# A change to a kernel

A Trainium2 kernel in raw Bass. Each change is traced through the code before it is run; then its result is given, and at the end why.

## The inputs

From the reference program:

~~~python
D_MODEL = 1024
BATCH = 1
SEQ = 1024
DEPTH = 1
GRID_W = 64
CTX_LEN = 256
EPS = 1e-6
DA_HEADS = 4
DA_D = 64
DA_DV = 2 * DA_D
ROPE_AXIS_DIM = DA_D // 2
ROPE_THETA = 10000.0
Q_BLOCK = 128
GDN_HEADS = 4
GDN_DK = 128
GDN_DV = 128
CONV_K = 3
CHUNK = 64
N_EXPERTS = 16
EXPERT_FF = 1024
CAP_FACTOR = 2
DA_QK = DA_HEADS * 2 * DA_D
DA_V = DA_HEADS * DA_DV
GDN_QK = GDN_HEADS * GDN_DK
GDN_V = GDN_HEADS * GDN_DV
GDN_QKV = 2 * GDN_QK + GDN_V
GDN_AB = 2 * 2 * GDN_HEADS
D_MIX = DA_V + GDN_V
IN_SPLIT_POINTS = (DA_QK, 2 * DA_QK, 2 * DA_QK + DA_V, 2 * DA_QK + DA_V + GDN_QKV, 2 * DA_QK + DA_V + GDN_QKV + GDN_V)
IN_COLS = 2 * DA_QK + DA_V + GDN_QKV + GDN_V + GDN_AB
SSM_WIDTH = D_MODEL // 2
SSM_GROUP = 16
SSM_GROUPS = SSM_WIDTH // SSM_GROUP
SSM_STATE = 64
N_HEADS = 8
HEAD_DIM = 64
ATTN_WIDTH = N_HEADS * HEAD_DIM
KV_DIM = HEAD_DIM
IDX_HEADS = 4
IDX_DIM = 64
INDEX_TOPK = 256
N_BRANCH = 2
D_FF = -(-8 * D_MODEL // (3 * 256)) * 256
RMS_EPS = 1e-6
DT_MIN = 1e-3
def setup_inputs(seed=0):
    out = dict(first_inputs(seed))
    for name, value in second_inputs(seed + 1).items():
        if name != "x":
            out[name + "_2"] = value
    return out
def setup_inputs(seed=0):
    import zlib
    import numpy as np
    out = dict(_drawn_inputs(seed))
    spreads = {}
    factors = {'b_mod': 3.756,
     'norm1_g': 3.579,
     'gdn_norm_g': 4.614,
     'lam_q1': 6.201,
     'lam_k1': 2.882,
     'lam_q2': 8.0,
     'lam_k2': 5.76,
     'da_subln_g': 4.333,
     'norm2_g': 4.183,
     'norm1_g_2': 5.786,
     'A_re_2': 64.0,
     'A_im_2': 33.184,
     'log_dt_2': 35.656,
     'B_re_2': 47.48,
     'B_im_2': 47.736,
     'C_re_2': 45.928,
     'C_im_2': 47.12,
     'b_glu_2': 48.995,
     'q_norm_g_2': 8.0,
     'k_norm_g_2': 8.0,
     'idx_k_norm_g_2': 8.0,
     'norm2_g_2': 3.576}
    for name, (base, spread) in spreads.items():
        noise = np.random.default_rng([zlib.crc32(name.encode()), seed]).standard_normal(out[name].shape)
        drawn = base * np.exp(spread * noise) if base else spread * noise
        out[name] = jnp.asarray(drawn.astype(out[name].dtype))
    for name, factor in factors.items():
        out[name] = (out[name] * factor).astype(out[name].dtype)
    return out
~~~

## The kernel

This version passes the check below. Parts that the changes do not touch are left out, as marked.

~~~python
from contextlib import ExitStack
import numpy as np
import concourse.bass as bass
from concourse import mybir
F32 = mybir.dt.float32
U32 = mybir.dt.uint32
I32 = mybir.dt.int32
I32 = mybir.dt.int32
ALU = mybir.AluOpType
ACT = mybir.ActivationFunctionType
AX = mybir.AxisListType.X
P = 128
D = 1024
KD = D // P
L = 1024
LC = 256
LA = LC + L
TC, TL, TA = LC // P, L // P, LA // P
# ... lines 19 to 23 left out
SG, SP, SN = 32, 16, 64
CH = 8
# ... lines 26 to 57 left out
class Arena:
    def __init__(self, tensor, words):
        self.tensor, self.words, self.used = tensor, words, {}
    def take(self, name, *shape, high=False):
        n = int(np.prod(shape))
        if high:
            at = self.words - n
            for a, b in sorted(self.used.values(), reverse=True):
                if b <= at:
                    break
                at = min(at, a - n)
        else:
            at = 0
            for a, b in sorted(self.used.values()):
                if at + n <= a:
                    break
                at = max(at, b)
        assert at >= 0 and at + n <= self.words, f"{name}: {at + n} of {self.words} words"
        assert name not in self.used, name
        self.used[name] = (at, at + n)
        v = self.tensor[:, at:at + n]
        if len(shape) > 1:
            axes = [f"a{i}" for i in range(len(shape))]
            v = v.rearrange(f"p ({' '.join(axes)}) -> p {' '.join(axes)}", **dict(zip(axes[:-1], shape)))
        return v
    def give(self, *names):
        for name in names:
            del self.used[name]
class Steps:
    def __init__(self, eng, sem, base=0):
        self.eng, self.sem, self.n = eng, sem, base
# ... lines 89 to 98 left out
def stage_entry(e):
    nc, A, ps = e.nc, e.arena, e.ps
# ... lines 101 to 108 left out
    junk, junk2 = A.take("junk", D), A.take("junk2", D)
    ss = A.take("ss", TA)
# ... lines 111 to 114 left out
    s_w, s_x = [e.sem(f"en_w{i}") for i in range(4)], [e.sem(f"en_x{i}") for i in range(TA)]
# ... lines 116 to 118 left out
    bank = lambda t, half: (5 + 2 * t + half) % 8
    s_w3 = e.sem("en_w3b")
    e.s_damm = e.keep_sem("dap_mm")
    with nc.Block() as block:
# ... lines 123 to 149 left out
        def _(pe):
            pe.wait_ge(s_silu, 1)
            def turned(t):
                pe.wait_ge(s_xn, t + 1)
                if t == 1:
                    pe.wait_ge(s_row, 1)
                elif t == 3:
                    pe.wait_ge(s_mod, 1)
                elif t >= 4:
                    pe.wait_ge(s_eva, t - 3)
                    pe.wait_ge(s_evd, t - 3)
                for k in range(KD):
                    last = nc.tensor.transpose(ps[:, bank(t, k // 4), (k % 4) * P:(k % 4 + 1) * P], xa[:, t, k * P:(k + 1) * P], e.ident)
                last.then_inc(s_tr, 1)
# ... lines 164 to 188 left out
        def _(act):
# ... lines 190 to 201 left out
            def root(t):
                act.wait_ge(s_rs, t + 1)
                nc.scalar.activation(ss[:, t:t + 1], ss[:, t:t + 1], ACT.Sqrt).then_inc(s_rt, 1)
# ... lines 205 to 259 left out
def stage_da_project(e):
    nc, A = e.nc, e.arena
# ... lines 262 to 284 left out
    first = {c: min(i for i, t in enumerate(tasks) if t[1] == c) for c in range(3)}
# ... lines 286 to 289 left out
    with nc.Block() as block:
# ... lines 291 to 311 left out
        def _(pe):
# ... lines 313 to 317 left out
            done = 0
# ... lines 319 to 401 left out
def stage_da(e):
    nc, A, ps = e.nc, e.arena, e.ps
# ... lines 404 to 408 left out
    o, ss, lamv, sub = e.o_da, e.ss_da, e.lamv, e.sub
# ... lines 410 to 425 left out
    with nc.Block() as block:
# ... lines 427 to 440 left out
        def _(pe):
# ... lines 442 to 453 left out
            def turn(i, g):
                if g == 0:
                    pe.wait_ge(s_comb, i + 1)
                    if i:
                        pe.wait_ge(s_aT, 2 * i)
                elif g == 1:
                    pe.wait_ge(s_aT0, i + 1)
                else:
                    pe.wait_ge(s_aT, 2 * i + 1)
                for j in GROUPS[g]:
                    ins = nc.tensor.transpose(ps[:, 6, (j % 4) * P:(j % 4 + 1) * P], pr[:, i % SLOTS, 0, j * P:(j + 1) * P], e.ident)
                ins.then_inc(s_tr, 1)
# ... lines 466 to 487 left out
        def _(act):
# ... lines 489 to 501 left out
            def squares(i):
                t, h = steps[i]
                act.wait_ge(s_o, i + 1)
                if i >= 2:
                    act.wait_ge(s_sq, i - 1)
                nc.scalar.activation(sq[:, i % 2], o[:, t, h * P:(h + 1) * P], ACT.Square, accum_out=ss[:, t, h:h + 1]).then_inc(s_sq, 1)
# ... lines 508 to 561 left out
def stage_gdn_project(e):
    nc, A = e.nc, e.arena
# ... lines 564 to 585 left out
    V = lambda b, sh: (xc[:, b, sh:sh + LC], xc[:, b, LC + 2 + sh:LC + 2 + sh + L])
# ... lines 587 to 591 left out
    o, ss, sub = e.o_da, e.ss_da, e.sub
# ... lines 593 to 600 left out
    first = lambda m, r: r == (0 if m >= GH else 1)
# ... lines 602 to 605 left out
    with nc.Block() as block:
# ... lines 607 to 627 left out
        def _(pe):
# ... lines 629 to 646 left out
            def logits(t):
                if t == 0:
                    pe.wait_ge(s_abw, 16)
                for k in range(KD):
                    ins = nc.tensor.matmul(e.ps[:, 4, 16 * t:16 * t + 16], e.hT[:, k, t * P:(t + 1) * P], wab[:, k], start=(k == 0), stop=(k == KD - 1))
                ins.then_inc(s_ab, 1)
# ... lines 653 to 657 left out
            def rows():
# ... lines 659 to 703 left out
        def _(act):
# ... lines 705 to 717 left out
            def root(i):
                n = ranges[norms[i][1]][1]
                act.wait_ge(s_ss, i + 1)
                if i >= NI:
                    act.wait_ge(s_nrm, i - NI + 1)
                nc.scalar.activation(inv[:, i % NI, 0:n], e.ps[:, 6 + i % 2, 0:n], ACT.Sqrt, bias=e.eps[:, 0:1]).then_inc(s_ln, 1)
# ... lines 724 to 845 left out
def stage_gdn(e):
    nc, A, ps = e.nc, e.arena, e.ps
    Y = A.take("f_Y", 2, TA, GH, P)
# ... lines 849 to 864 left out
    S = A.take("f_state", 2, 2, GH, P)
# ... lines 866 to 870 left out
    e.w_o = A.tensor[:, A.words - KD * D:A.words].rearrange("p (k n) -> p k n", n=D)
    e.s_wo = e.keep_sem("or_wo")
# ... lines 873 to 875 left out
    blk_d, inv_d, invt_d = (nc.dram_tensor(f"gd_{n}", (3, P, 1024), F32).ap() for n in ("blk", "inv", "invt"))
# ... lines 877 to 879 left out
    bank = lambda i: ps[:, i, :].rearrange("p (h n) -> p h n", h=GH)
# ... lines 881 to 892 left out
    turned, kt_tr = e.sem("gd_turned"), both("kttr")
# ... lines 894 to 906 left out
    with nc.Block() as block:
        @block.sync
        def _(sp):
# ... lines 910 to 948 left out
            def inverses_in(g):
                lo, hi = groups[g]
                sp.wait_ge(inv_st[g], 32)
                for d in range(2):
                    straight, turn = (inv_d, invt_d) if d == 0 else (invt_d, inv_d)
# ... lines 954 to 1175 left out
        def _(act):
# ... lines 1177 to 1203 left out
            def gate_out(g):
# ... lines 1205 to 1207 left out
                nc.scalar.activation(go[:, g % 2], ps[:, 6 + g % 2, :], ACT.Copy).then_inc(gate_ev, 1)
# ... lines 1209 to 1223 left out
            for s in range(TA):
# ... lines 1225 to 1228 left out
                for d in range(2):
                    act.wait_ge(u_mm[d], s + 1)
                    nc.scalar.activation(U[:, d], bank(d), ACT.Copy).then_inc(u_in[d], 1)
# ... lines 1232 to 1240 left out
                if lat and s in firsts[0]:
                    for d in range(2):
                        act.wait_ge(o_mm[d], s - TC + 1)
                        nc.scalar.activation(og(chunk[d][s] - TC), bank(2 + d), ACT.Copy).then_inc(o_ev[d], 1)
# ... lines 1245 to 1250 left out
        def _(dve):
            TT = nc.vector.tensor_tensor
            step, pst = Steps(dve, own), Steps(dve, pstep)
            def turn(g):
                lo, hi = groups[g]
                if g >= 1:
                    dve.wait_ge(blk_st[g - 1], 128)
                dve.wait_ge(nb, 2 * hi)
                for b in range(4):
                    ins = nc.vector.transpose(TB[q32(b), 0:GH * (hi - lo)].rearrange("p u c -> p (u c)"),
                                              Y[q32(b), 1, lo:hi, :, q32(b)].rearrange("p s h c -> p (s h) c"))
                ins.then_inc(turned, 1)
# ... lines 1263 to 1282 left out
            for n, (d, s, c) in enumerate(unit):
                dve.wait_ge(dec, n + 1)
                dve.wait_ge(kk_mm, n + 1)
                nc.vector.scalar_tensor_tensor(out=Y[:, d, s], in0=bank(4 + n % 2), scalar=-1.0, in1=GR[:, n % 4],
                                               op0=ALU.mult, op1=ALU.mult).then_inc(nb, 1)
                if (n + 1) % 8 == 0:
                    turn(n // 8)
# ... lines 1290 to 1294 left out
            turn(2)
# ... lines 1296 to 1306 left out
            for s in range(TA):
                lat = s >= TC
                for d in range(2):
                    c = chunk[d][s]
                    dve.wait_ge(r_mm[d], s + 1)
                    TT(KT[:, eg_slot(s, d)], e.gvt[:, c].rearrange("p (h n) -> p h n", h=GH), bank(d), ALU.subtract).then_inc(r_in[d], 1)
# ... lines 1313 to 1333 left out
    A.give("f_rows", "f_bk0", "f_bk1", "f_bt", "f_tb", "f_tmp", "f_ptmp", "f_xta", "f_xtb", "f_go", "f_eg", "f_kt", "f_kd", "f_u", "f_state", "f_gs", "f_p5", "f_p6",
           "g_small", "gqT", "gkT", "gvt")
def stage_gdn_out(e):
    nc, A = e.nc, e.arena
    e.catB = A.take("catB", GH, L)
    gate = A.take("gate", GH, L)
    gn = A.take("gdn_norm", 1)
    e.rows, e.g2 = A.take("rows", 4, D), A.take("norm2", D)
    e.w_r, e.s_wr = A.take("w_r", KD, NE), e.keep_sem("or_wr")
    A.take("w_o", KD, D, high=True)
    assert A.used["w_o"][1] == A.words
    e.s_rows2, e.s_g2 = e.keep_sem("go_rows"), e.keep_sem("go_g2")
    sq = A.take("gsq", 2, GH * GD)
    ss = A.take("gss", TL, GH)
    s_in, s_gate, s_sq, s_ss, s_rt, s_own, s_y, s_tr, s_silu, s_ev = (
        e.sem(f"go_{n}") for n in ("in", "gate", "sq", "ss", "rt", "own", "y", "tr", "silu", "ev"))
    h4 = lambda v: v.rearrange("p (h n) -> p h n", h=GH)
    with nc.Block() as block:
        @block.sync
        def _(sp):
            sp.dma_start(gate, e.gate_dram.rearrange("h p n -> p h n")).then_inc(s_gate, 16)
            with nc.allow_non_contiguous_dma("gain by channel"):
                sp.dma_start(gn, e.in_["gdn_norm_g"][0].rearrange("(p a) -> p a", a=1)).then_inc(s_in, 16)
            sp.dma_start(e.w_o[:, 4:], e.in_["w_out"][0].rearrange("(k p) n -> p k n", p=P)[:, 4:]).then_inc(e.s_wo, 16)
            for i in range(2):
                sp.wait_ge(e.s_rowst[i], 64)
            sp.dma_start(e.rows, e.rows_dram.partition_broadcast(P)).then_inc(e.s_rows2, 16)
            sp.dma_start(e.g2, broadcast_rows(e.in_["norm2_g"][0])).then_inc(e.s_g2, 16)
            sp.dma_start(e.w_r, e.in_["w_router"][0].rearrange("(k p) n -> p k n", p=P)).then_inc(e.s_wr, 16)
        @block.scalar
        def _(act):
# ... lines 1365 to 1371 left out
            for h in range(GH):
                nc.scalar.activation(gate[:, h], gate[:, h], ACT.Silu).then_inc(s_silu, 1)
        @block.vector
        def _(dve):
# ... lines 1376 to 1386 left out
            def gated(t):
                dve.wait_ge(s_tr, t + 1)
                tok = slice(t * P, (t + 1) * P)
                nc.vector.scalar_tensor_tensor(out=e.catB[:, :, tok], in0=h4(e.ps[:, 4 + t % 4, :]), scalar=gn[:, 0:1], in1=gate[:, :, tok],
# ... lines 1391 to 1399 left out
        def _(pe):
            def turn(t):
                pe.wait_ge(s_y, t + 1)
                if t >= 4:
                    pe.wait_ge(s_ev, t - 3)
                for h in range(GH):
                    ins = nc.tensor.transpose(e.ps[:, 4 + t % 4, h * P:(h + 1) * P], e.og(t)[:, h * P:(h + 1) * P], e.ident)
                ins.then_inc(s_tr, 1)
            def first_half(t, j):
                for k in range(4):
                    nc.tensor.matmul(e.ps[:, 2 * t + j, :], e.catA[:, k, t * P:(t + 1) * P], e.w_o[:, k, j * 512:(j + 1) * 512], start=(k == 0), stop=(k == 3))
            pe.wait_ge(e.s_wo, 16)
# ... lines 1412 to 1414 left out
            turn(0)
            turn(1)
            first_half(1, 1)
            for t in range(2, TL):
                turn(t)
    A.give("gate", "gdn_norm", "gsq", "gss", "f_Y")
def stage_out_router(e):
    nc, A, ps = e.nc, e.arena, e.ps
    e.affT = A.take("affT", L // 2, high=True)
    x1 = A.take("x1", TL, D)
    w = e.w_o
    xr = A.take("x_ring", 2, D)
    wr, s_w = e.w_r, e.s_wr
    h2 = A.take("h2", 2, D)
    h2T = A.take("h2T", 2, KD, P)
    junk = A.take("junk", D)
# ... lines 1431 to 1442 stand in the diff
        @block.sync
        def _(sp):
            for t in range(TL):
                if t >= 2:
                    sp.wait_ge(s_x1, 2 * (t - 1))
                sp.dma_start(xr[:, t % 2], e.in_["x"][0, t * P:(t + 1) * P, :]).then_inc(s_x[t % 2], 16)
        @block.gpsimd
        def _(pool):
            pool.wait_ge(e.s_rows2, 16)
            pool.wait_ge(e.s_g2, 16)
            nc.gpsimd.tensor_tensor(e.rows[:, 2], e.rows[:, 2], e.g2, ALU.mult).then_inc(s_gain, 1)
            for t in range(TL + 1):
                if t < TL:
                    pool.wait_ge(s_x1, 2 * (t + 1))
                    pool.dma_start(e.x_dram[t * P:(t + 1) * P, :], x1[:, t]).then_inc(s_xst, 16)
                if t:
                    pool.wait_ge(s_h2, t)
                    pool.dma_start(e.h_dram[(t - 1) * P:t * P, :], h2[:, (t - 1) % 2]).then_inc(s_hst[(t - 1) % 2], 16)
# ... lines 1461 to 1464 left out
        def _(pe):
            def turn(t):
                pe.wait_ge(s_h2, t + 1)
                if t:
                    pe.wait_ge(s_hT, t)
                for k in range(KD):
                    ins = nc.tensor.transpose(ps[:, 4 + k // 4, (k % 4) * P:(k % 4 + 1) * P], h2[:, t % 2, k * P:(k + 1) * P], e.ident)
                ins.then_inc(s_tr, 1)
            def logits(t):
                pe.wait_ge(s_hT, t + 1)
                if t == 0:
                    pe.wait_ge(s_w, 16)
# ... lines 1477 to 1495 stand in the diff
            for q in range(4):
                ins = nc.tensor.transpose(ps[0:2 * NE, 7, q * P:(q + 1) * P], pr[:, 2 * q:2 * q + 2].rearrange("p a n -> p (a n)"), e.ident)
            ins.then_inc(s_at, 1)
        @block.scalar
        def _(act):
            def squares(t):
                act.wait_ge(s_x1, 2 * (t + 1))
                if t:
                    act.wait_ge(s_sq, t)
                nc.scalar.activation(junk, x1[:, t], ACT.Square, accum_out=ss[:, t:t + 1]).then_inc(s_sq, 1)
            def root(t):
                act.wait_ge(s_var, t + 1)
                nc.scalar.activation(ss[:, t:t + 1], ss[:, t:t + 1], ACT.Sqrt).then_inc(s_rt, 1)
            def turned(t):
                act.wait_ge(s_tr, t + 1)
# ... lines 1511 to 1521 stand in the diff
        @block.vector
        def _(dve):
            step = Steps(dve, s_own)
            def residual(t):
                if t == 0:
                    dve.wait_ge(e.s_rows2, 16)
                for j in range(2):
                    c = slice(512 * j, 512 * j + 512)
                    dve.wait_ge(s_mm, 2 * t + j + 1)
                    nc.vector.tensor_tensor(x1[:, t, c], ps[:, 2 * (t % 2) + j, :], e.rows[:, 0, c], ALU.mult).then_inc(s_x1a, 1)
                    dve.wait_ge(s_x1a, 2 * t + j + 1)
                    if j == 0:
                        dve.wait_ge(s_x[t % 2], 16 * (t // 2 + 1))
                    nc.vector.tensor_tensor(x1[:, t, c], x1[:, t, c], xr[:, t % 2, c], ALU.add).then_inc(s_x1, 1)
            def spread(t):
                v = ss[:, t:t + 1]
                dve.wait_ge(s_sq, t + 1)
                step(nc.vector.tensor_scalar(v, v, 1.0 / D, EPS, ALU.mult, ALU.add))
                nc.vector.reciprocal(v, v).then_inc(s_var, 1)
            def modulated(t):
                b = t % 2
                dve.wait_ge(s_rt, t + 1)
                if t == 0:
                    dve.wait_ge(s_gain, 1)
                if t >= 2:
                    dve.wait_ge(s_hst[b], 16 * (t // 2))
# ... lines 1548 to 1557 stand in the diff
            step(nc.vector.tensor_reduce(sm[:, 0], lg, AX, ALU.max))
            nc.vector.tensor_tensor(pr, lg, all_(sm[:, 0]), ALU.subtract).then_inc(s_mx, 1)
            dve.wait_ge(s_ex, 1)
            step(nc.vector.tensor_reduce(sm[:, 1], pr, AX, ALU.add))
            step(nc.vector.reciprocal(sm[:, 2], sm[:, 1]))
# ... lines 1563 to 1569 stand in the diff
    e.gateT, e.idxT = A.take("gateT", NE), A.take("idxT", NE)
    H = 2 * NE
    names = ("gate", "up", "down")
    e.W = {n: A.take("w_" + n, 2, 4, FF) for n in names}
    val = A.take("val", CAP)
    idx = A.take("idx", CAP)
    idf = A.take("idxf", CAP)
    back = A.take("back", 2, CAP)
    both = A.take("both", 4, NE)
    s_max, s_idx, s_rep, s_f, s_tr, s_own = (e.sem(f"ch_{n}") for n in ("max", "idx", "rep", "f", "tr", "own"))
    idx_u = idx.bitcast(U32)
    e.s_we = {n: [e.keep_sem(f"ex_{n}{i}") for i in range(2)] for n in names}
    with nc.Block() as block:
# ... lines 1583 to 1589 left out
        def _(dve):
            step = Steps(dve, s_own)
            a = e.affT[0:H, :]
            for r in range(CAP // 8):
                s8 = slice(8 * r, 8 * r + 8)
# ... lines 1595 to 1610 left out
            step(nc.vector.tensor_tensor(d, low_i, i0, ALU.subtract))
# ... lines 1612 to 1623 left out
    A.give("val", "idx", "idxf", "back", "both", "affT")
def stage_experts(e):
    nc, A, ps = e.nc, e.arena, e.ps
    names = ("gate", "up", "down")
    W, s_w = e.W, e.s_we
    TG, TU = (A.take(f"w_sums_{n}", 3, 4, 512, high=True) for n in ("gate", "up"))
    xe = A.take("xe", D)
    xT = A.take("xT", 2, KD, P)
    SA = A.take("x_sums", 3, 4, 64)
    C = A.take("products", 3, 512)
    um = A.take("up_moved", 512)
    y = A.take("y", D)
    hT = A.take("hidT", KD, P)
    hid = e.rows[:, 0]
    e.x_out = A.tensor[:, A.words - TL * D:A.words].rearrange("p (t n) -> p t n", n=D)
# ... lines 1639 to 1642 left out
    s_k1, s_k5, s_u1, s_u2, s_c22, s_c12, s_c21 = (e.sem(f"ex_{n}") for n in ("k1", "k5", "u1", "u2", "c22", "c12", "c21"))
# ... lines 1644 to 1647 left out
    T = {"gate": TG, "up": TU}
    c12, c21, c22 = C[:, 0], C[:, 1], C[:, 2]
    lo, hi = slice(0, 64), slice(64, 128)
    a11, a12, a21, a22 = (lambda i, k0=k0, r=r: xT[:, i % 2, k0:k0 + 4, r] for k0, r in ((0, lo), (4, lo), (0, hi), (4, hi)))
    S1, S2, S4 = (SA[:, j] for j in range(3))
    X, Y, Z, V = range(4)
    src = {n: e.in_["w_" + n][0].rearrange("e (p k) n -> e p k n", k=KD) for n in names}
    J, AR, AI, DT = SG // 2, 0, 1, 2
    e.s_small = e.keep_sem("st_in")
    g = lambda n: e.in_[n + "_2"][0]
    with nc.Block() as block:
        @block.sync
        def _(sp):
# ... lines 1661 to 1672 left out
            sp.dma_start(e.rows[:, 1], broadcast_rows(e.in_["final_g"])).then_inc(s_fgain, 16)
            sp.dma_start(e.rows[:, 2], broadcast_rows(e.in_["norm1_g_2"][0])).then_inc(s_fgain, 16)
            def load(n, i, half):
                sp.dma_start(W[n][:, half], src[n][i, :, 4 * half:4 * half + 4, :]).then_inc(s_w[n][half], 16)
            for i in range(NE):
# ... lines 1678 to 1680 left out
                if i + 1 < NE:
                    sp.wait_ge(s_t3, 2 * i + 2)
                    sp.wait_ge(s_p, 7 * i + 1)
                    load("gate", i + 1, 0)
# ... lines 1685 to 1688 left out
                if i + 1 < NE:
                    sp.wait_ge(s_t4, 2 * i + 2)
                    sp.wait_ge(s_p, 7 * i + 6)
                    load("gate", i + 1, 1)
# ... lines 1693 to 1697 left out
        def _(pool):
# ... lines 1699 to 1711 left out
            nc.gpsimd.tensor_tensor(e.rows[:, 2], e.rows[:, 2], e.rows[:, 1], ALU.mult).then_inc(e.s_gains, 1)
            pool.wait_ge(e.s_gains, 1)
            nc.gpsimd.tensor_tensor(e.rows[:, 1], e.rows[:, 1], e.rows[:, 1], ALU.mult).then_inc(e.s_gains, 1)
# ... lines 1715 to 1721 left out
        def _(pe):
            def pair(bank, left, right, first, last):
                for k in range(4):
                    nc.tensor.matmul(ps[lo, bank, :], left[:, k], right["gate"][:, k], start=first and k == 0, stop=last and k == 3, skip_group_check=not first)
                    ins = nc.tensor.matmul(ps[hi, bank, :], left[:, k], right["up"][:, k], start=first and k == 0, stop=last and k == 3, skip_group_check=not first)
# ... lines 1727 to 1731 left out
            def turn(rows, signal):
                for k in range(KD):
                    ins = nc.tensor.transpose(ps[:, 6 + k // 4, (k % 4) * P:(k % 4 + 1) * P], rows.rearrange("p (m k) -> p k m", k=KD)[:, k], e.ident)
                ins.then_inc(signal, 1)
# ... lines 1736 to 1753 left out
            for i in range(NE):
# ... lines 1755 to 1764 left out
                if i:
                    pe.wait_ge(s_c12, i)
# ... lines 1767 to 1774 left out
                if i:
                    pe.wait_ge(s_c21, i)
# ... lines 1777 to 1788 left out
                pe.wait_ge(s_u2, i + 1)
# ... lines 1790 to 1793 left out
        def _(act):
            def rows_in(i):
# ... lines 1796 to 1798 left out
                nc.scalar.activation(xT[:, i % 2], ps[:, 6:8, :].rearrange("p a (b c) -> p (a b) c", c=P), ACT.Copy).then_inc(s_xT, 1)
            def opened(out, gate, up, signal):
                nc.scalar.activation(out, gate, ACT.Silu)
                nc.scalar.activation(um[lo], up, ACT.Copy).then_inc(signal, 1)
            rows_in(0)
            for i in range(NE):
                if i:
                    act.wait_ge(s_c21, i)
                    nc.scalar.activation(hid[hi, 0:512], c21[lo], ACT.Silu).then_inc(s_g21, 1)
# ... lines 1808 to 1810 left out
                nc.scalar.activation(c12, ps[:, X, :], ACT.Copy).then_inc(s_k1, 1)
                if i:
# ... lines 1813 to 1815 left out
                    nc.scalar.activation(hT, ps[:, 6:8, :].rearrange("p a (b c) -> p (a b) c", c=P), ACT.Copy).then_inc(s_hT, 1)
# ... lines 1817 to 1819 left out
                nc.scalar.activation(c22, ps[:, Z, :], ACT.Copy).then_inc(s_k5, 1)
# ... lines 1821 to 1824 left out
                act.wait_ge(s_c22, i + 1)
                nc.scalar.activation(hid[hi, 512:], c22[lo], ACT.Silu).then_inc(s_g22, 1)
                act.wait_ge(s_c12, i + 1)
                act.wait_ge(s_m11, i + 1)
                opened(hid[lo, 512:], c12[lo], c12[hi], s_g12)
            act.wait_ge(s_c21, NE)
            nc.scalar.activation(hid[hi, 0:512], c21[lo], ACT.Silu).then_inc(s_g21, 1)
            act.wait_ge(s_ht, NE)
            act.wait_ge(s_d, 2 * (NE - 1))
            nc.scalar.activation(hT, ps[:, 6:8, :].rearrange("p a (b c) -> p (a b) c", c=P), ACT.Copy).then_inc(s_hT, 1)
        @block.vector
        def _(dve):
            TT = nc.vector.tensor_tensor
            def first_sums(i, of):
                for n in of:
# ... lines 1840 to 1842 left out
                    TT(T[n][:, 0], B[n]["12"], B[n]["11"], ALU.subtract).then_inc(s_t1, 1)
            def token_sums(i):
# ... lines 1845 to 1847 left out
                TT(S1, a21(i), a22(i), ALU.add).then_inc(s_sa, 1)
                dve.wait_ge(s_sa, 4 * i + 1)
                TT(S2, S1, a11(i), ALU.subtract).then_inc(s_sa, 1)
                dve.wait_ge(s_sa, 4 * i + 2)
                TT(S4, a12(i), S2, ALU.subtract).then_inc(s_sa, 1)
                TT(a21(i), a11(i), a21(i), ALU.subtract).then_inc(s_sa, 1)
            def last_corner(i):
                dve.wait_ge(s_p, 7 * i + 7)
                TT(c21, c21, ps[:, V, :], ALU.add).then_inc(s_c21, 1)
                dve.wait_ge(s_g21, i + 1)
                TT(hid[hi, 0:512], hid[hi, 0:512], c21[hi], ALU.mult).then_inc(s_m21, 1)
# ... lines 1859 to 1866 left out
            for i in range(NE):
                if i:
                    last_corner(i - 1)
                for n in names[0:2]:
                    dve.wait_ge(s_w[n][1], 16 * (i + 1))
                    dve.wait_ge(s_t1, 2 * i + 2)
                    TT(T[n][:, 1], B[n]["22"], T[n][:, 0], ALU.subtract).then_inc(s_t2, 1)
                dve.wait_ge(s_p, 7 * i + 2)
                dve.wait_ge(s_t2, 2 * i + 2)
                for n in names[0:2]:
                    TT(T[n][:, 0], B[n]["22"], B[n]["12"], ALU.subtract).then_inc(s_t3, 1)
                if i:
                    output(i - 1)
                for j, n in enumerate(names[0:2]):
                    dve.wait_ge(s_t2, 2 * i + j + 1)
                    TT(T[n][:, 2], B[n]["21"], T[n][:, 1], ALU.subtract).then_inc(s_t4, 1)
                dve.wait_ge(s_p, 7 * i + 4)
                dve.wait_ge(s_k1, i + 1)
                TT(c12, c12, ps[:, Y, :], ALU.add).then_inc(s_u1, 1)
                dve.wait_ge(s_u1, i + 1)
                TT(c21, c12, ps[:, V, :], ALU.add).then_inc(s_u2, 1)
# ... lines 1888 to 1909 left out
def stage_between(e):
    nc, A, ps = e.nc, e.arena, e.ps
    e.w_p2, e.s_wp2 = A.take("w_p2", 3, KD, 512, high=True), [e.keep_sem(f"p2_w{i}") for i in range(3)]
    e.hT2 = A.take("hT2", KD, L)
    x, s_x = e.x_out, e.s_xout
    x2 = A.take("x2", 4, D)
    xn = A.take("xn", 3, D)
    junk = A.take("junk", 2, D)
    ss = A.take("ss", 2, TL)
# ... lines 1919 to 1926 left out
    with nc.Block() as block:
# ... lines 1928 to 1953 left out
        def _(act):
            def squares(t):
                act.wait_ge(s_x[t], 16)
                if t >= 4:
                    act.wait_ge(s_s1, t - 3)
                nc.scalar.activation(x2[:, t % 4], x[:, t], ACT.Square, scale=D ** -0.5, accum_out=ss[:, 0, t:t + 1]).then_inc(s_sq, 1)
            def turned(t):
                for j in range(2):
                    act.wait_ge(s_tr, 2 * t + j + 1)
                    nc.scalar.activation(e.hT2[:, 4 * j:4 * j + 4, t * P:(t + 1) * P],
                                         ps[:, (2 * t + j) % 8, :].rearrange("p (a b) -> p a b", b=P), ACT.Copy).then_inc(s_ev, 1)
# ... lines 1965 to 2005 left out
def stage_project2(e):
    nc, A, ps = e.nc, e.arena, e.ps
# ... lines 2008 to 2015 left out
    J = SG // 2
# ... lines 2017 to 2022 left out
    V = A.take("V", 2 * J, CH, SP, high=True)
# ... lines 2024 to 2034 left out
    ss = A.take("ss", TL, G)
# ... lines 2036 to 2048 left out
    (AR, AI, DT, T1, MAG, MAG8, TH, KK, R, SN_, CS, R2, ABR, ABI, DEN, NR_, CR, CI, X1, X2, P2R, P2I, P4R, P4I, P8R, P8I, FR, FI, G1, G2) = range(30)
    c_ = lambda i: q[:, i]
    with nc.Block() as block:
# ... lines 2052 to 2129 left out
        def _(act):
# ... lines 2131 to 2140 left out
            def squares(t):
                if t >= 2:
                    act.wait_ge(s_ss, t - 1)
                act.wait_ge(s_ev, TL + t + 1)
                nc.scalar.activation(sq[:, t % 2], r[:, t, 0:G * HD], ACT.Square).then_inc(s_sq, 1)
# ... lines 2146 to 2316 left out
        ins = nc.vector.tensor_scalar(junk[j][:, 0:b.shape[-1]], b, cand.bitcast(F32)[:, j:j + 1], 0.0, ALU.is_ge, ALU.add, accum_out=count[:, j:j + 1])
# ... lines 2318 to 2329 left out
        step(nc.vector.scalar_tensor_tensor(out=cand, in0=cand, scalar=1 << (n - 1), in1=drop, op0=ALU.bitwise_xor, op1=ALU.bitwise_xor))
# ... lines 2331 to 2342 left out
        step(nc.vector.scalar_tensor_tensor(out=equal[:, 0:w], in0=rank[:, 0:w], scalar=room[:, j:j + 1], in1=equal[:, 0:w], op0=ALU.is_le, op1=ALU.mult))
        step(nc.vector.scalar_tensor_tensor(out=b, in0=b, scalar=t, in1=equal[:, 0:w], op0=ALU.is_gt, op1=ALU.add))
def stage_ssm(e):
    nc, A, ps = e.nc, e.arena, e.ps
    J = SG // 2
# ... lines 2348 to 2360 left out
    Y = A.take("Y", CH, 512)
# ... lines 2362 to 2383 left out
    with nc.Block() as block:
# ... lines 2385 to 2423 left out
        def _(pe):
# ... lines 2425 to 2441 left out
            def gate(c):
# ... lines 2443 to 2546 left out
        def _(dve):
# ... lines 2548 to 2563 left out
            for b in range(4):
# ... lines 2565 to 2583 left out
                T = t1.rearrange("p (j c) -> p j c", j=4)
# ... lines 2585 to 2600 left out
    nc, A, ps = e.nc, e.arena, e.ps
# ... lines 2602 to 2712 left out
def stage_sparse(e):
    nc, A, ps = e.nc, e.arena, e.ps
# ... lines 2715 to 2737 left out
    with nc.Block() as block:
# ... lines 2739 to 2754 left out
        def _(pe):
            def logits(k):
                a, i, d = duos[k]
                if k:
                    pe.wait_ge(s_pm, 2 * k)
                for c in range(0, (i + 1) * P, 512):
                    w = min(512, (i + 1) * P - c)
                    for m in range(2):
                        hh = slice(64 * m, 64 * m + 64)
                        ins = nc.tensor.matmul(ps[:, 2 * m + c // 512, 0:w], e.hd[hh, d, i * P:(i + 1) * P], e.hd[hh, KB, c:c + w], start=True, stop=True)
                ins.then_inc(s_lg, 1)
# ... lines 2766 to 2775 left out
            def turn(k, m):
                a, i, d = duos[k]
                pe.wait_ge(s_nm, 2 * k + m + 1)
                if 2 * k + m:
                    pe.wait_ge(s_pT, 2 * k + m)
                for b in range(i + 1):
                    ins = nc.tensor.transpose(ps[:, 4 + b // 4, (b % 4) * P:(b % 4 + 1) * P], pr[:, k % 2, m, b * P:(b + 1) * P], e.ident)
                ins.then_inc(s_tr, 1)
# ... lines 2784 to 2806 left out
        def _(act):
# ... lines 2808 to 2813 left out
            def turned(k, m):
                a, i, d = duos[k]
                act.wait_ge(s_tr, 2 * k + m + 1)
                if k:
                    act.wait_ge(s_pv, k)
                nc.scalar.activation(pT[:, m, 0:i + 1], ps[:, 4:6, :].rearrange("p a (b c) -> p (a b) c", c=P)[:, 0:i + 1], ACT.Copy).then_inc(s_pT, 1)
# ... lines 2820 to 2906 left out
def stage_merge(e):
    nc, A, ps = e.nc, e.arena, e.ps
# ... lines 2909 to 2911 left out
    S, T, T4 = A.take("w_sums", 4, 2, 512), A.take("y_sums", 3, 2, 512), A.take("y_sum4", 2, 512)
# ... lines 2913 to 2920 left out
    bank = lambda q, i: ps[:, 4 * (q % 2) + i, :]
    group = lambda u: 5 * (u // 4) + 1 + u % 4
    s_first, s_copied, s_c11, s_z11, s_mm, s_fifth, s_sum, s_t, s_u, s_c21, s_c22, s_free, s_done, s_pool, s_own, s_pown = (
        e.sem(f"mg_{n}") for n in ("first", "copied", "c11", "z11", "mm", "fifth", "sum", "t", "u", "c21", "c22", "free", "done", "pool", "own", "pown"))
# ... lines 2925 to 2928 left out
    with nc.Block() as block:
# ... lines 2930 to 2945 left out
        def _(pe):
            def product(out, w, y, m, start, stop, join=False):
                for k in range(2):
                    ins = nc.tensor.matmul(out, w[:, k, m * P:(m + 1) * P], y[:, k], start=start and k == 0, stop=stop and k == 1, skip_group_check=join)
                return ins
# ... lines 2951 to 3116 left out
def stage_out2(e):
    nc, A, ps = e.nc, e.arena, e.ps
# ... lines 3119 to 3123 left out
    xr = A.take("x_ring", 2, D)
    g = A.take("gain", 2, D)
    h = A.take("h", 2, D)
    junk = A.take("junk", D)
    ss = A.take("ss", TL)
    s_x = [e.sem(f"o2_xin{i}") for i in range(2)]
# ... lines 3130 to 3132 left out
    with nc.Block() as block:
# ... lines 3134 to 3151 left out
        def _(pe):
            def turn(t):
                pe.wait_ge(s_h, t + 1)
                if t >= 2:
                    pe.wait_ge(s_ev, 2 * (t - 1))
                for k in range(KD):
                    ins = nc.tensor.transpose(ps[:, 4 + 2 * (t % 2) + k // 4, (k % 4) * P:(k % 4 + 1) * P], h[:, t % 2, k * P:(k + 1) * P], e.ident)
                    if k % 4 == 3:
                        ins.then_inc(s_tr, 1)
# ... lines 3161 to 3175 left out
        def _(act):
            def squares(t):
                act.wait_ge(s_x4, t + 1)
                if t:
                    act.wait_ge(s_sq, t)
                nc.scalar.activation(junk, e.x4[:, t], ACT.Square, accum_out=ss[:, t:t + 1]).then_inc(s_sq, 1)
            def root(t):
                act.wait_ge(s_var, t + 1)
                nc.scalar.activation(ss[:, t:t + 1], ss[:, t:t + 1], ACT.Sqrt).then_inc(s_rt, 1)
            def turned(t):
                for j in range(2):
                    act.wait_ge(s_tr, 2 * t + j + 1)
                    nc.scalar.activation(e.hT3[:, 4 * j:4 * j + 4, t * P:(t + 1) * P], ps[:, 4 + 2 * (t % 2) + j, :].rearrange("p (a b) -> p a b", b=P), ACT.Copy).then_inc(s_ev, 1)
# ... lines 3189 to 3196 left out
        def _(dve):
            step = Steps(dve, s_own)
            def residual(t):
                dve.wait_ge(s_x[t % 2], 16 * (t // 2 + 1))
                nc.vector.scalar_tensor_tensor(out=e.x4[:, t], in0=xr[:, t % 2], scalar=e.r3[:, t:t + 1], in1=g[:, 0], op0=ALU.mult, op1=ALU.mult).then_inc(s_x3, 1)
                dve.wait_ge(s_x3, t + 1)
                dve.wait_ge(s_mm, t + 1)
                nc.vector.tensor_tensor(two(e.x4[:, t]), two(e.x4[:, t]), ps[:, 2 * (t % 2):2 * (t % 2) + 2, :], ALU.add).then_inc(s_x4, 1)
            def spread(t):
                v = ss[:, t:t + 1]
                dve.wait_ge(s_sq, t + 1)
                step(nc.vector.tensor_scalar(v, v, 1.0 / D, EPS, ALU.mult, ALU.add))
                nc.vector.reciprocal(v, v).then_inc(s_var, 1)
            def modulated(t):
                dve.wait_ge(s_rt, t + 1)
                if t == 0:
                    dve.wait_ge(s_g[1], 16)
                if t >= 2:
                    dve.wait_ge(s_tr, 2 * (t - 1))
                nc.vector.scalar_tensor_tensor(out=h[:, t % 2], in0=e.x4[:, t], scalar=ss[:, t:t + 1], in1=g[:, 1], op0=ALU.mult, op1=ALU.mult).then_inc(s_h, 1)
# ... lines 3217 to 3222 left out
def stage_ffn_up(e):
    nc, A, ps = e.nc, e.arena, e.ps
# ... lines 3225 to 3232 left out
    s_mm, s_ws, s_hs, s_ev, s_u, s_c, s_sg, s_h = (e.sem(f"fu_{n}") for n in ("mm", "ws", "hs", "ev", "u", "c", "sg", "h"))
    src = [e.in_[n][0].rearrange("(k p) n -> p k n", p=P) for n in ("w_ffn_gate_2", "w_ffn_up_2")]
    half = lambda k0, n0: e.hT3[:, k0:k0 + 4, n0:n0 + 512]
    B11, B12, B21, B22 = half(0, 0), half(0, 512), half(4, 0), half(4, 512)
    room = e.x4.rearrange("p a (b n) -> p (a b) n", n=512)
    T1, T2, T4 = (room[:, 4 * i:4 * i + 4] for i in range(3))
    T3 = B12
    tt = [room[:, 12:16], products]
    a11, a12, a21, a22 = (lambda q, i=i, k0=k0: w[:, q % 3, k0:k0 + 4, i * P:(i + 1) * P] for i, k0 in ((0, 0), (0, 4), (1, 0), (1, 4)))
    s1, s2, s4 = (lambda q, i=i: WS[:, q % 2, i] for i in range(3))
    X, Y, Z, W = (lambda q, i=i: ps[:, 4 * (q % 2) + i, :] for i in range(4))
    with nc.Block() as block:
# ... lines 3245 to 3263 left out
        def _(pe):
            def product(q, out, left, right, first, last, sums=None):
                for k in range(4):
                    if sums is not None and q == 0:
                        pe.wait_ge(s_hs, sums + 2 * k)
                    ins = nc.tensor.matmul(out(q), left[:, k], right[:, k], start=first and k == 0, stop=last and k == 3, skip_group_check=not first)
                ins.then_inc(s_mm, 1)
# ... lines 3271 to 3359 left out
def stage_ffn_down(e):
    nc, A, ps = e.nc, e.arena, e.ps
    KC = DFF // P // 2
# ... lines 3363 to 3366 left out
    B11 = lambda c: e.w_down0[:, c] if c < 2 else b11[:, c - 2]
    B12, B21, B22 = (lambda c, b=b: b[:, c] for b in (b12, b21, b22))
    A11, A12, A21, A22 = (lambda c, i=i, k=k: e.hid[:, k * KC + c, 512 * i:512 * i + 512] for i, k in ((0, 0), (0, 1), (1, 0), (1, 1)))
    T1 = T2 = T4 = B12
    T3 = B11
    S1 = S4 = A21
    S2 = S3 = A11
    N1, N5, N6, N3, N7, N2, N4 = range(7)
# ... lines 3375 to 3381 left out
    s_p1, s_p5, s_u2, s_out = (e.sem(f"fd_{n}") for n in ("p1", "p5", "u2", "out"))
# ... lines 3383 to 3386 left out
    X, Z = 0, 4
    with nc.Block() as block:
# ... lines 3389 to 3453 left out
        def _(dve):
            TT = nc.vector.tensor_tensor
            product = lambda n: dve.wait_ge(s_mm, KC * n + KC)
# ... lines 3457 to 3519 left out
        tensor = ctx.enter_context(nc.sbuf_tensor("arena", [P, words], F32))
        e.ps = ctx.enter_context(nc.psum_tensor("psum", [P, 8, 512], F32))
        e.arena = Arena(tensor, words)
# ... lines 3523 to 3530 left out
        e.catA = e.arena.take("catA", 4, L)
# ... lines 3532 to 3558 left out
~~~

## The check

Each version is built for the chip and then run in the instruction-level simulator with its race detector on. The run must end, and the outputs must be finite and agree with the reference within bounds. A version can fail by a data race, a semaphore race, a deadlock, NaN or inf, wrong values, a read of memory that it has not written, or a refusal by the build. The simulator fills memory that was never written with NaN and refuses most reads of bytes that still belong to an earlier tile.

## Change 1, to the kernel above

~~~diff
--- before.py
+++ after.py
@@ -1431,12 +1431,25 @@
     ss = A.take("ss", TL)
     sm = A.take("r_small", 3, TL)
     pr = A.take("r_probs", TL, NE)
+    T1, T2, T3, T4 = (A.take(f"w_sum{n}", 4, 512) for n in (1, 2, 3, 4))
+    first, fifth = A.take("first", 512), A.take("fifth", 512)
     e.x_dram = nc.dram_tensor("x_scratch", (L, D), F32).ap()
     e.h_dram = nc.dram_tensor("h_scratch", (L, D), F32).ap()
     s_x, s_hst = [e.sem(f"or_xin{i}") for i in range(2)], [e.keep_sem(f"or_hst{i}") for i in range(2)]
     s_mm, s_x1, s_x1a, s_sq, s_var, s_rt, s_own, s_h2, s_tr, s_hT, s_lg, s_mx, s_ex, s_pr, s_at, s_gain = (
         e.sem(f"or_{n}") for n in ("mm", "x1", "x1a", "sq", "var", "rt", "own", "h2", "tr", "hT", "lg", "mx", "ex", "pr", "at", "gain"))
     s_xst = e.keep_sem("or_xst")
+    s_ws, s_blk, s_ls, s_first, s_fifth, s_c11, s_u2, s_c12, s_u3, s_c22, s_c21 = (
+        e.sem(f"or_{n}") for n in ("wsum", "blk", "lsum", "first", "fifth", "c11", "u2", "c12", "u3", "c22", "c21"))
+    lo, hi = slice(0, 512), slice(512, D)
+    B11, B12, B21, B22 = w[:, 0:4, lo], w[:, 0:4, hi], w[:, 4:8, lo], w[:, 4:8, hi]
+    a11, a12, a21, a22 = (lambda u, c=c, i=i: c[:, :, (2 * u + i) * P:(2 * u + i + 1) * P] for c, i in ((e.catA, 0), (e.catB, 0), (e.catA, 1), (e.catB, 1)))
+    S1 = S4 = a21
+    S2 = S3 = a11
+    N1, N5, N6, N2, N3, N7, N4 = range(7)
+    X, Z, Y, V = range(4)
+    NU = TL // 2
+    done = lambda u, n: 7 * (u - 1) + n + 1
     slot = lambda t: 2 * (t % 4) + t // 4
     cat = lambda k: e.catA[:, k] if k < 4 else e.catB[:, k - 4]
     with nc.Block() as block:
@@ -1477,19 +1490,57 @@
                 for k in range(KD):
                     ins = nc.tensor.matmul(ps[:, 6, slot(t) * NE:(slot(t) + 1) * NE], h2T[:, t % 2, k], wr[:, k], start=(k == 0), stop=(k == KD - 1))
                 ins.then_inc(s_lg, 1)
+            def product(bank, l, r, start):
+                for k in range(4):
+                    ins = nc.tensor.matmul(ps[:, bank, :], l[:, k], r[:, k], start=start and k == 0, stop=k == 3, skip_group_check=not start)
+                ins.then_inc(s_blk, 1)
             pe.wait_ge(e.s_wo, 32)
-            for t in range(TL):
+            for t in range(2):
                 for j in range(2):
-                    if t >= 2:
-                        pe.wait_ge(s_x1a, 2 * (t - 2) + j + 1)
-                    for k in range(0 if t >= 2 else 4, KD):
-                        if t and j == 1 and k == 4:
-                            turn(t - 1)
-                        ins = nc.tensor.matmul(ps[:, 2 * (t % 2) + j, :], cat(k)[:, t * P:(t + 1) * P], w[:, k, j * 512:(j + 1) * 512],
-                                               start=(k == 0), stop=(k == KD - 1), skip_group_check=t < 2)
+                    for k in range(4, KD):
+                        ins = nc.tensor.matmul(ps[:, 2 * t + j, :], cat(k)[:, t * P:(t + 1) * P], w[:, k, j * 512:(j + 1) * 512], start=False, stop=(k == KD - 1), skip_group_check=True)
                     ins.then_inc(s_mm, 1)
-                if t:
-                    logits(t - 1)
+            for u in range(1, NU):
+                if u == 1:
+                    pe.wait_ge(s_x1a, 1)
+                else:
+                    pe.wait_ge(s_c11, u - 1)
+                product(X, a11(u), B11, True)
+                if u == 1:
+                    pe.wait_ge(s_x1a, 2)
+                else:
+                    pe.wait_ge(s_c12, u - 1)
+                pe.wait_ge(s_ls, 4 * (u - 1) + 1)
+                pe.wait_ge(s_ws, 1)
+                product(Z, S1(u), T1, True)
+                turn(2 * u - 2)
+                if u == 1:
+                    pe.wait_ge(s_x1a, 3)
+                else:
+                    pe.wait_ge(s_u3, u - 1)
+                pe.wait_ge(s_ls, 4 * (u - 1) + 2)
+                pe.wait_ge(s_ws, 2)
+                product(Y, S2(u), T2, True)
+                turn(2 * u - 1)
+                logits(2 * u - 2)
+                pe.wait_ge(s_first, u)
+                product(X, a12(u), B21, False)
+                logits(2 * u - 1)
+                pe.wait_ge(s_fifth, u)
+                pe.wait_ge(s_ls, 4 * (u - 1) + 3)
+                product(Z, S4(u), B22, False)
+                pe.wait_ge(s_u2, u)
+                pe.wait_ge(s_ls, 4 * (u - 1) + 4)
+                pe.wait_ge(s_ws, 3)
+                product(Y, S3(u), T3, False)
+                if u == 1:
+                    pe.wait_ge(s_x1a, 4)
+                else:
+                    pe.wait_ge(s_c21, u - 1)
+                pe.wait_ge(s_ws, 4)
+                product(V, a22(u), T4, True)
+            turn(TL - 2)
+            logits(TL - 2)
             turn(TL - 1)
             logits(TL - 1)
             pe.wait_ge(s_pr, 1)
@@ -1511,11 +1562,29 @@
                 if t >= 2:
                     act.wait_ge(s_lg, t - 1)
                 nc.scalar.activation(h2T[:, t % 2], ps[:, 4:6, :].rearrange("p a (b c) -> p (a b) c", c=P), ACT.Copy).then_inc(s_hT, 1)
-            for t in range(TL):
-                if t:
-                    turned(t - 1)
-                squares(t)
-                root(t)
+            squares(0)
+            root(0)
+            squares(1)
+            root(1)
+            for u in range(1, NU):
+                act.wait_ge(s_blk, done(u, N1))
+                if u > 1:
+                    act.wait_ge(s_u3, u - 1)
+                nc.scalar.activation(first, ps[:, X, :], ACT.Copy).then_inc(s_first, 1)
+                if u > 1:
+                    squares(2 * u - 1)
+                    root(2 * u - 1)
+                act.wait_ge(s_blk, done(u, N5))
+                if u > 1:
+                    act.wait_ge(s_c22, u - 1)
+                nc.scalar.activation(fifth, ps[:, Z, :], ACT.Copy).then_inc(s_fifth, 1)
+                turned(2 * u - 2)
+                turned(2 * u - 1)
+                squares(2 * u)
+                root(2 * u)
+            squares(TL - 1)
+            root(TL - 1)
+            turned(TL - 2)
             turned(TL - 1)
             act.wait_ge(s_mx, 1)
             nc.scalar.activation(pr, pr, ACT.Exp).then_inc(s_ex, 1)
@@ -1548,10 +1617,69 @@
                     dve.wait_ge(s_tr, t - 1)
                 step(nc.vector.scalar_tensor_tensor(out=h2[:, b], in0=x1[:, t], scalar=ss[:, t:t + 1], in1=e.rows[:, 2], op0=ALU.mult, op1=ALU.mult))
                 nc.vector.tensor_tensor(h2[:, b], h2[:, b], e.rows[:, 1], ALU.add).then_inc(s_h2, 1)
-            for t in range(TL):
-                residual(t)
-                spread(t)
-                modulated(t)
+            TT = nc.vector.tensor_tensor
+            gate = e.rows[:, 0]
+            def first_sum(u):
+                TT(S1(u), a21(u), a22(u), ALU.add).then_inc(s_ls, 1)
+            dve.wait_ge(e.s_wo, 32)
+            TT(T1, B12, B11, ALU.subtract).then_inc(s_ws, 1)
+            dve.wait_ge(s_ws, 1)
+            TT(T2, B22, T1, ALU.subtract).then_inc(s_ws, 1)
+            residual(0)
+            TT(T3, B22, B12, ALU.subtract).then_inc(s_ws, 1)
+            spread(0)
+            modulated(0)
+            first_sum(1)
+            residual(1)
+            for u in range(1, NU):
+                ta, tb = 2 * u, 2 * u + 1
+                va, vb = x1[:, ta], x1[:, tb]
+                dve.wait_ge(s_blk, done(u, N1))
+                dve.wait_ge(s_ls, 4 * (u - 1) + 1)
+                TT(S2(u), S1(u), a11(u), ALU.subtract).then_inc(s_ls, 1)
+                spread(ta - 1)
+                modulated(ta - 1)
+                dve.wait_ge(s_blk, done(u, N5))
+                dve.wait_ge(s_ls, 4 * (u - 1) + 2)
+                TT(S4(u), a12(u), S2(u), ALU.subtract).then_inc(s_ls, 1)
+                if u == 1:
+                    dve.wait_ge(s_ws, 2)
+                    TT(T4, B21, T2, ALU.subtract).then_inc(s_ws, 1)
+                dve.wait_ge(s_blk, done(u, N6))
+                dve.wait_ge(s_ls, 4 * (u - 1) + 3)
+                TT(S3(u), a22(u), S2(u), ALU.subtract).then_inc(s_ls, 1)
+                dve.wait_ge(s_first, u)
+                TT(va[:, hi], first, ps[:, Y, :], ALU.add).then_inc(s_u2, 1)
+                dve.wait_ge(s_blk, done(u, N2))
+                TT(va[:, lo], ps[:, X, :], gate[:, lo], ALU.mult).then_inc(s_c11, 1)
+                if u + 1 < NU:
+                    first_sum(u + 1)
+                dve.wait_ge(s_blk, done(u, N3))
+                dve.wait_ge(s_u2, u)
+                TT(va[:, hi], va[:, hi], ps[:, Z, :], ALU.add).then_inc(s_c12, 1)
+                dve.wait_ge(s_c12, u)
+                step(TT(va[:, hi], va[:, hi], gate[:, hi], ALU.mult))
+                dve.wait_ge(s_c11, u)
+                dve.wait_ge(s_x[0], 16 * (u + 1))
+                TT(va, va, xr[:, 0], ALU.add).then_inc(s_x1, 2)
+                dve.wait_ge(s_blk, done(u, N7))
+                TT(vb[:, lo], first, ps[:, Y, :], ALU.add).then_inc(s_u3, 1)
+                dve.wait_ge(s_u3, u)
+                dve.wait_ge(s_fifth, u)
+                TT(vb[:, hi], vb[:, lo], fifth, ALU.add).then_inc(s_c22, 1)
+                dve.wait_ge(s_c22, u)
+                step(TT(vb[:, hi], vb[:, hi], gate[:, hi], ALU.mult))
+                dve.wait_ge(s_x[1], 16 * (u + 1))
+                TT(vb[:, hi], vb[:, hi], xr[:, 1, hi], ALU.add).then_inc(s_x1, 1)
+                spread(ta)
+                dve.wait_ge(s_blk, done(u, N4))
+                TT(vb[:, lo], vb[:, lo], ps[:, V, :], ALU.add).then_inc(s_c21, 1)
+                dve.wait_ge(s_c21, u)
+                step(TT(vb[:, lo], vb[:, lo], gate[:, lo], ALU.mult))
+                TT(vb[:, lo], vb[:, lo], xr[:, 1, lo], ALU.add).then_inc(s_x1, 1)
+                modulated(ta)
+            spread(TL - 1)
+            modulated(TL - 1)
             all_ = lambda v: v.unsqueeze(2).broadcast_to([P, TL, NE])
             lg = ps[:, 6, 0:TL * NE].rearrange("p (t n) -> p t n", n=NE)
             dve.wait_ge(s_lg, TL)
@@ -1563,7 +1691,7 @@
             nc.vector.tensor_tensor(pr, pr, all_(sm[:, 2]), ALU.mult).then_inc(s_pr, 1)
             dve.wait_ge(s_at, 1)
             nc.vector.tensor_copy(e.affT[0:2 * NE, :], ps[0:2 * NE, 7, :]).then_inc(s_own, 1)
-    A.give("x1", "w_o", "x_ring", "w_r", "h2", "h2T", "junk", "ss", "r_small", "r_probs", "catA", "catB", "norm2")
+    A.give("x1", "w_o", "x_ring", "w_r", "h2", "h2T", "junk", "ss", "r_small", "r_probs", "w_sum1", "w_sum2", "w_sum3", "w_sum4", "first", "fifth", "catA", "catB", "norm2")
 def stage_choose(e):
     nc, A, ps = e.nc, e.arena, e.ps
     e.q_small, e.Bn, e.Cn = A.take("q_small", 40, SG // 2), A.take("Bn", 2, SG // 2, SP), A.take("Cn", 2, 4, P)
~~~

### Trace

1. Hunks in order.
 - Hunk 1 adds arena buffers `T1`..`T4` (4x512 words each), `first` and `fifth` (512 each), and eleven semaphores. It adds views of `w` (`B11`..`B22`) and of `catA`/`catB` (`a11`..`a22`), the aliases S1=S4=a21 and S2=S3=a11, the banks X,Z,Y,V=0,1,2,3, NU=4, and `done(u,n)=7(u-1)+n+1`.
 - Hunk 2 (PE): tiles 0 and 1 finish as before. Tiles 2..7 become three units of seven products on banks 0..3, with the turns and logits moved between them.
 - Hunk 3 (ACT): evacuates X to `first` and Z to `fifth`, and reorders squares, root and turned.
 - Hunk 4 (DVE): weight sums, token sums, combinations, gate and residual.
 - Hunk 5 gives the new buffers back.

2. Algebra. Rows are tokens 2u and 2u+1; the contraction halves are catA (with w 0:4) and catB (with w 4:8). T1=B12-B11, T2=B22-T1, T3=B22-B12, T4=B21-T2. S1=a21+a22, S2=S1-a11, S4=a12-S2. S3 is `a22(u), S2(u), ALU.subtract`, which is a11-a21, correct even though a21 is gone by then.
 X=N1+N2=C11. `va[:, hi]`=N1+N6, then Z=N5+N3 is added, giving C12. `vb[:, lo]`=N1+N6+N7=U3. vb hi=U3+N5=C22. vb lo+N4=C21, and the sign is right because T4 is negated. The values are those of the plain product up to fp32 rounding.

3. Product indices. PE issues X a11, Z S1, Y S2, X a12, Z S4, Y S3, V a22. This is the order N1, N5, N6, N2, N3, N7, N4 of `range(7)`. For u=1, s_blk runs 1..7; for u=3, 15..21. `done(3,N4)`=21 matches the total.

4. In-place token sums: can an overwrite beat a matmul read? S2 over a11 waits `done(u, N1)`; S4 over S1 waits `done(u, N5)`; S3 over S2 waits `done(u, N6)`. a12 and a22 are never written.
 Between DVE instructions, S2 waits s_ls 4(u-1)+1, S4 waits +2 and S3 waits +3. The Trainium skill on the VectorE says that its DRAIN does not make a same-engine read-after-write safe.
 s_ls after `first_sum(1)` is 1, then 2, 3, 4; `first_sum(2)` makes 5=4·1+1, which is what u=2 expects. u=3 ends at 12. PE waits +1, +2, +3, +4 before S1, S2, S4, S3. `first_sum(u+1)` touches other token columns. Initial PE work reads only catB tokens 0 and 1. Ordered.

5. Weight sums. `dve.wait_ge(e.s_wo, 32)` covers both weight DMAs, as PE's own wait does. s_ws 1..4 are T1, T2, T3, T4 in DVE order. T2 waits 1, T4 waits 2. PE waits 1, 2, 3, 4 before N5, N6, N7, N4. Each T is written once and only read afterwards.

6. Banks at the first trip. Residual reads of banks 0,1,2,3 raise s_x1a to 1,2,3,4, and N1, N5, N6, N4 wait exactly those.
 Later trips: N1 waits s_c11 (DVE's read of X), N5 waits s_c12 (read of Z), N6 waits s_u3 (last read of Y), N4 waits s_c21 (read of V).
 Inside a trip: N2 waits s_first before writing X, N3 waits s_fifth before writing Z, N7 waits s_u2 before writing Y. DVE reads X after N2, Z after N3, Y after N6 and again after N7. ACT's read of Z precedes N3, hence DVE's read of Z. No bank is held by two engines at once.

7. Does accumulation survive the interruption? N1, N5, N6 and N4 start at k=0. N2, N3 and N7 use start=False. The Trainium skill on PSUM says last_mm has no effect on the bits and a synchronised read of a partial sum mid-group is allowed. No other start lands in banks 0..2 between; turns use 4 and 5, logits 6. `skip_group_check=not start` covers reopening. The earlier stage's `first_half` with stop at k=3, continued here for tiles 0 and 1, has the same form.

8. `first` and `fifth`. ACT rewrites `first` after s_u3 u-1, whose instruction is the last reader; the earlier reader (s_u2) is waited on before s_c12. `fifth` is rewritten after s_c22 u-1, its only reader. DVE reads wait s_first (before u2) and s_fifth (before C22). Both are written before any read.

9. s_x1. Residuals 0 and 1 make 4. At u: +2 by the full-row va add, giving 4u+2, then vb hi +1 and vb lo +1, giving 4u+4. Consumers wait 2(t+1): t=2 wants 6, t=3 wants 8, t=7 wants 16. All match.
 The ring: load t=4 waits 6, after va of u=1 read slot 0; load t=5 waits 8, after both halves read slot 1. `s_x[0], 16 * (u + 1)` equals t//2+1 for t=2u.
 Is one compute increment of 2 legal? The Trainium skill's quick reference says compute semaphores go by 1, DMA by 16; no printed line shows another 2. A small build doubt remains.

10. DVE chains on x1. c12 is waited, then `step` on the gate multiply, then s_c11 before the full-row add. vb: u3, c22, step, add; c21, step, add. `Steps` internals are left out, but `spread` depends on it in the same way. `gate` is row 0, awaited by s_rows2 in `residual(0)`. Each combination takes at most one PSUM input.

11. Deadlock, u=1. PE N1 (s_x1a 1), N5 (ls 1, ws 1), turn(0): s_h2 1 from `modulated(0)` before the loop. `modulated(0)` needs root(0), second on ACT, which needs spread(0): fine. squares(1) needs s_x1 4, from `residual(1)`.
 root(1) blocks ACT until DVE's spread(1), which comes after N1 and S2 and needs only squares(1). ACT then does first, fifth, turned(0). PE turn(1) needs s_h2 2 and s_hT 1: both available. logits(1) needs turned(1), which is next on ACT. DVE's u2 needs s_first; N2 then follows.
 spread(2) needs squares(2), ACT's next, after the va add. modulated(2) needs root(2), s_tr 1 and store 0; pool issues store 0 after s_x1 4.

12. Middle trip u=2: ACT first, squares(3), root(3). DVE runs spread(3) right after N1/S2, so root(3) advances, and fifth follows. turn(3) needs s_hT 3: turned(2) needs s_tr 3 and s_lg 1, both earlier.
 Last: PE turn(6) needs modulated(6), which ends u=3. ACT runs squares(7), root(7), then turned(6); root(7) needs spread(7), which follows modulated(6). turn(7) and logits(7) close. modulated(7) needs s_tr 6 and store 5, issued after s_x1 14. No cycle.

13. Space. The new 9216 words join x1, w_o, cats, rows, rings and the rest, about 47.8k words. The expert stage already holds three 8192-word weights, two 6144-word sums and others, near 50k. The total therefore looks safe; fragmentation depends on left-out allocations. Existing names are taken before the new ones, so their places do not move. The give list returns all six new names.

14. Weighing. No fault was established. Residual doubts are the increment by 2, unseen semaphore totals, fragmentation, and rounding near a routing tie. The riskiest access is S4 written over S1 in catA, closed by `dve.wait_ge(s_blk, done(u, N5))`. The forecast is a pass.

Verdict before the run: it passes the check (chance of passing: 88 in 100).

### Result

The version passed the check. It also gave the right result on a Trainium2 chip.

## Why change 1 passed

A near version failed with a data race:

~~~text
RaceCondition: Single-core race (core 0)
WRITE(arena) without proper synchronization with prior op READ(arena) which is PE instruction #3134, but this WRITE is only synchronized with PE instructions through #3133.
Prior Instruction I-8246 :  PE Matmult wait:S[or_blk]>=1 out=[dt.float32@psum_set+3584:[[4096, 32], [1, 128]]] in=[dt.float32@arena_set:[[53100, 128], [1, 128]], dt.float32@arena_set+29762:[[53100, 128], [1, 32]]] start_tensor_calc=True stop_tensor_calc=True is_transpose=True tile_size=(128, 32) tile_position=(0, 0) 
[cut]
~~~

From that version to this one (the hunks that bear on the fault; 6 others are left out):

~~~diff
--- before.py
+++ after.py
@@ -1440,5 +1440,5 @@
         e.sem(f"or_{n}") for n in ("mm", "x1", "x1a", "sq", "var", "rt", "own", "h2", "tr", "hT", "lg", "mx", "ex", "pr", "at", "gain"))
     s_xst = e.keep_sem("or_xst")
-    s_ws, s_pr, s_ls, s_first, s_fifth, s_c11, s_u2, s_c12, s_u3, s_c22, s_c21 = (
+    s_ws, s_blk, s_ls, s_first, s_fifth, s_c11, s_u2, s_c12, s_u3, s_c22, s_c21 = (
         e.sem(f"or_{n}") for n in ("wsum", "blk", "lsum", "first", "fifth", "c11", "u2", "c12", "u3", "c22", "c21"))
     lo, hi = slice(0, 512), slice(512, D)
@@ -1494,5 +1494,5 @@
                 for k in range(4):
                     ins = nc.tensor.matmul(ps[:, bank, :], l[:, k], r[:, k], start=start and k == 0, stop=k == 3, skip_group_check=not start)
-                ins.then_inc(s_pr, 1)
+                ins.then_inc(s_blk, 1)
             pe.wait_ge(e.s_wo, 32)
             for t in range(2):
~~~

What the near version got wrong is a name, not the product schedule. The stage already holds `s_pr`: DVE raises it on the final `pr` multiply, and PE's `pe.wait_ge(s_pr, 1)` holds the last transposes until then. The line that keeps this intact gives the product counter its own name: `s_ws, s_blk, s_ls, ...`, raised by `ins.then_inc(s_blk, 1)`.

The near version unpacked the new semaphore `or_blk` into `s_pr` and hid the old one. The 21 products had then already raised it, so PE's wait for 1 held nothing back. The message shows this: a transpose with `wait:S[or_blk]>=1`, output at word 3584, which is 7 x 512 and so bank 7, and a 32-word input, two tiles of 16 from `pr`. A write to the arena was ordered only through PE #3133, not after this read, #3134. The writer is not named; likely it is DVE's subtract into `pr`, ordered by `s_lg` after the last logits matmul. The deciding rule, from code and message, is that a wait protects only if its count cannot be reached before the intended producer raises it.

The schedule also holds: S4 overwrites S1 after `done(u, N5)`, S3 overwrites S2 after `done(u, N6)`, and each bank's next product waits for its last reader.

The trace in hindsight. Steps 4, 6, 11 and 12 decided it, and the counts of steps 3, 4 and 9 recompute: 21 products, 12 token sums, `s_x1` reaching 16. The trace listed eleven new semaphores but never compared their Python names with those already bound, so it missed the risk the near version hit. The pass settles the doubts about the increment of 2, space and fragmentation, and routing ties for this input; the chip run also gave the right result. Step 10 leaned on the left-out body of `Steps`, and step 13 on left-out allocations.

To carry over. When a change adds semaphores to a long stage by tuple unpacking, compare each new Python name with every name already bound there, and check that older waits still refer to the semaphore their producer raises.
